# A change to a kernel

A Trainium2 kernel in raw Bass. Each change is traced through the code before it is run; then its result is given, and at the end why.

## The inputs

From the reference program:

~~~python
D_MODEL = 1024
BATCH = 1
SEQ = 256
DEPTH = 2
N_EVEN = (DEPTH + 1) // 2
N_ODD = DEPTH // 2
D_FF = 2816
RMS_EPS = 1e-6
ROPE_THETA = 10000.0
GLA_HEADS = 4
GLA_DK = 64
GLA_DV = 128
GLA_GATE_RANK = 16
GLA_GATE_TAU = 16.0
GLA_CHUNK = 64
POOL_WINDOWS = (2, 4, 8, 16)
POOL_GROUPS = 4
POOL_GROUP_DIM = 128
POOL_DIM = POOL_GROUPS * POOL_GROUP_DIM
ATT_HEADS = 8
ATT_KV_HEADS = 2
ATT_HEAD_DIM = 128
IDX_HEADS = 4
IDX_DIM = 64
TOPK_MAX = 256
Q_BLOCK = 128
EVEN_SIZES = (GLA_HEADS * GLA_DK, GLA_HEADS * GLA_DK, GLA_HEADS * GLA_DV, GLA_HEADS * GLA_DV, GLA_GATE_RANK, POOL_DIM)
EVEN_IN = sum(EVEN_SIZES)
EVEN_SPLITS = tuple(int(s) for s in np.cumsum(EVEN_SIZES)[:-1])
EVEN_MIX = GLA_HEADS * GLA_DV + POOL_DIM
ODD_SIZES = (ATT_HEADS * ATT_HEAD_DIM, ATT_KV_HEADS * ATT_HEAD_DIM, ATT_KV_HEADS * ATT_HEAD_DIM, IDX_HEADS * IDX_DIM, IDX_DIM, IDX_HEADS)
ODD_IN = sum(ODD_SIZES)
ODD_SPLITS = tuple(int(s) for s in np.cumsum(ODD_SIZES)[:-1])
DEPTH_2 = 1
def setup_inputs(seed=0):
    out = dict(first_inputs(seed))
    for name, value in second_inputs(seed + 1).items():
        if name != "x":
            out[name + "_2"] = value
    return out
def setup_inputs(seed=0):
    import zlib
    import numpy as np
    out = dict(_drawn_inputs(seed))
    spreads = {}
    factors = {'ffn2_norm': 3.265,
     'gla_out_norm': 3.535,
     'pool_scale': 2.679,
     'ffn1_norm_2': 6.562,
     'mix_norm_2': 8.0,
     'mla_q_lat_norm_2': 8.0,
     'mla_kv_lat_norm_2': 8.0,
     'mla_q_nope_gain_2': 8.0,
     'mla_q_rope_gain_2': 8.0,
     'mla_k_nope_gain_2': 8.0,
     'mla_k_rope_gain_2': 8.0,
     'fox_q_gain_2': 8.0,
     'fox_k_gain_2': 8.0,
     'b_gate_2': 37.188,
     'ffn2_norm_2': 7.416}
    for name, (base, spread) in spreads.items():
        noise = np.random.default_rng([zlib.crc32(name.encode()), seed]).standard_normal(out[name].shape)
        drawn = base * np.exp(spread * noise) if base else spread * noise
        out[name] = __import__('jax').numpy.asarray(drawn.astype(out[name].dtype))
    for name, factor in factors.items():
        out[name] = (out[name] * factor).astype(out[name].dtype)
    return out
~~~

## The kernel

This version passes the check below. Parts that the changes do not touch are left out, as marked.

~~~python
from contextlib import ExitStack
import numpy as np
import concourse.bass as bass
from concourse import mybir
ALU = mybir.AluOpType
ACT = mybir.ActivationFunctionType
AX = mybir.AxisListType.X
F32 = mybir.dt.float32
F32R = mybir.dt.float32r
I32 = mybir.dt.int32
D = 1024
FF = 2816
# ... lines 13 to 19 left out
def constants():
    t = np.arange(128)
    ident = np.eye(128, dtype=np.float32)
    masks = [np.tile(np.eye(128, dtype=np.int32), (1, 2))]
    for s in LEVELS:
        i = t[(t // s) % 2 == 1]
        m = (t[:, None] // (2 * s) == i[None, :] // (2 * s)) & ((t[:, None] // s) % 2 == 0)
        masks.append(np.tile(m.astype(np.int32), (1, 2)))
    masks = np.ascontiguousarray(np.concatenate(masks, axis=1))
# ... lines 29 to 49 left out
    return {"c_ident": ident, "c_masks": masks, "c_win0": win0, "c_win1": win1,
# ... lines 51 to 53 left out
        self.sem, self.step, self.count, self.at, self.known = sem, step, 0, {}, False
    def mark(self, *names):
        self.count += self.step
        for n in names:
            assert self.at.get(n) == (self.count if self.known else None), n
            self.at[n] = self.count
        return self.sem
# ... lines 61 to 69 left out
    def wait_ge(self, sem, value):
        if self.seen.get(sem.name, 0) < value:
            self.seen[sem.name] = value
            self.e.wait_ge(sem, value)
class Counting:
    def op(self, *args, **kwargs):
        return self
    matmul = transpose = copy = mul = activation = tensor_tensor = tensor_scalar = tensor_copy = op
# ... lines 78 to 85 left out
        self.act, self.key, self.k_off, self.at = act, key, k_off, {}
# ... lines 87 to 90 left out
class Ffn:
    def __init__(self, name, x, gate, g0, up, u0, down, XT):
        self.name, self.x = name, x
        chunks = [(c, min(512, FF - c)) for c in range(0, FF, 512)]
        self.g = [Job(f"{name}g{i}", gate, full_blocks(D), [(g0 + c, n)], XT, ("xt", x)) for i, (c, n) in enumerate(chunks)]
        self.u = [Job(f"{name}u{i}", up, full_blocks(D), [(u0 + c, n)], XT, ("xt", x)) for i, (c, n) in enumerate(chunks)]
        self.d = [Job(f"{name}d{i}", down, full_blocks(FF), [(512 * i, 512)], None, (name, "ht")) for i in range(2)]
    def order(self):
        g, u = self.g, self.u
        o = [(g[0], 0), (u[0], 0), (g[0], 1), (u[0], 1)]
        for c in range(1, 6):
            o += [(g[c], 0), (g[c], 1), (u[c], 0), (u[c], 1)]
        return o + [(d, i) for d in self.d for i in range(6)]
# ... lines 104 to 111 left out
def both(job):
    return [(job, i) for i in range(len(job.blocks))]
def bc(ap, dim, n):
    a = ap.unsqueeze(dim)
    shape = list(a.shape)
    shape[dim] = n
    return a.broadcast_to(shape)
def program(nc, T, out):
    with ExitStack() as ctx:
# ... lines 121 to 124 left out
        ps = ctx.enter_context(nc.psum_tensor("ps", [128, 8, 512], F32))
# ... lines 126 to 137 left out
        s_turn = signal("s_turn")
        s_act = signal("s_act")
        s_dve = signal("s_dve")
# ... lines 141 to 146 left out
        X = sb("X", [128, 2, D])
        XT = Turned(sb("xt_hi", [128, 8, 256], F32R), sb("xt_lo", [128, 8, 256], F32R))
# ... lines 149 to 158 left out
        RS = sb("RS", [128, 2])
# ... lines 160 to 163 left out
        def col_jobs(name, w, K, ranges, act, key):
            return [Job(f"{name}{i}", w, full_blocks(K), [r] if isinstance(r, tuple) else r, act, key)
                    for i, r in enumerate(ranges)]
        wi1, wo1, wi2, wo2 = (T[n] for n in ("ffn1_wi", "ffn1_wo", "ffn2_wi", "ffn2_wo"))
        a1 = Ffn("a1", "in", wi1[0], 0, wi1[0], FF, wo1[0], XT)
        a2 = Ffn("a2", "gla", wi2[0], 0, wi2[0], FF, wo2[0], XT)
        b1 = Ffn("b1", "a2", wi1[1], 0, wi1[1], FF, wo1[1], XT)
# ... lines 171 to 178 stand in the diff
        di, dk, dq0, dq1, dv = col_jobs("dsa", T["odd_w_in"][0], D,
                                        [(1536, 324), (1024, 256), (0, 512), (512, 512), (1280, 256)], XT, ("xt", "b1"))
        d_out = col_jobs("dsa_out", T["odd_w_out"][0], D, [(0, 512), (512, 512)], YT, ("yt", "dsa"))
        lat, fq, fk, fv, *gate2 = col_jobs("mla", T["w_in_2"][0], D, [[(0, 352), (1888, 8)], (352, 512), (864, 512), (1376, 512)]
                                           + [(1896 + 512 * i, 512) for i in range(4)], XT, ("xt", "c1"))
        qb = [Job(f"qb{i}", T["mla_w_qb_2"][0], [(0, 2, (128, 64))], [c], YT, ("yt", "lat")) for i, c in enumerate([(0, 512), (512, 256)])]
        kvb = [Job(f"kvb{i}", T["mla_w_kvb_2"][0], [(0, 1, 128)], [(512 * i, 512)], YT, ("yt", "lat"), 2) for i in range(2)]
        bm = col_jobs("bm", T["w_branch_mla_2"][0], 512, [(0, 512), (512, 512)], YT, ("yt", "mla"))
        bf = col_jobs("bf", T["w_branch_fox_2"][0], 512, [(0, 512), (512, 512)], YT, ("yt", "fox"))
        for j in bf:
            j.k_off = 4
# ... lines 190 to 196 stand in the diff
                + together(lat, fq) + both(fk) + [(fv, 0), (qb[0], 0), (fv, 1), (qb[1], 0)]
                + [(gate2[0], 0), (kvb[0], 0), (gate2[0], 1), (kvb[1], 0)] + both(gate2[1]) + both(gate2[2]) + both(gate2[3])
                + [(bf[0], 0), (bf[1], 0), (bm[0], 0), (bm[1], 0)] + together(*c_out) + c2.order())
        for v, (job, i) in enumerate(plan):
            job.at[i] = v
        def pieces(v):
            job, i = plan[v]
# ... lines 204 to 208 left out
        class Pair:
            def __init__(self, name):
                i = pair_of[name]
                self.ap = ps[:, 2 * i:2 * i + 2, :]
                self.flat = self.ap.rearrange("p b n -> p (b n)")
        gcols, at = {}, 0
# ... lines 215 to 232 left out
        for name, src, n in gain_rows:
# ... lines 234 to 252 left out
        gains_of = {"in": lambda kt: G0[:, kt:kt + 1], "a1": lambda kt: gain("mx", kt), "gla": lambda kt: gain("f2", kt),
# ... lines 254 to 272 left out
        with ExitStack() as sc:
            a1.room(lambda *a: sb(*a, c=sc))
        early.close()
        with ExitStack() as sc:
            masks = sb("g_masks", [128, 1152], I32, sc)
# ... lines 278 to 282 left out
            AL = sb("g_al", [128, 2, 16], F32, sc)
            ALT = sb("g_alt", [16, 256], F32, sc)
            QK = sb("g_qk", [128, 2, 512], F32, sc)
# ... lines 286 to 288 left out
            gQT = sb("g_qt", [128, 2, 256], F32, sc)
            gKT = sb("g_kt", [128, 2, 256], F32, sc)
# ... lines 291 to 295 left out
            Kx = sb("g_kx", [128, 2, 2, 256], F32, sc)
            Qx = sb("g_qx", [128, 2, 2, 128], F32, sc)
            ST = sb("g_st", [128, 4, 2, 128], F32, sc)
            STX = sb("g_stx", [128, 4, 128], F32, sc)
# ... lines 300 to 327 left out
        final_gain = sb("final_gain", [128, D], F32, fin)
# ... lines 329 to 333 left out
        with ExitStack() as sc:
# ... lines 335 to 338 left out
            FQ = sb("m_fq", [128, 2, 512], F32, sc)
            FK = sb("m_fk", [128, 2, 512], F32, sc)
# ... lines 341 to 357 left out
        def rope_parts(x, heads, f0, step, f, spare, tt):
            cos, sin, nsin = (bc(trig[:, tt, i, f0:f0 + step * (f - 1) + 1:step], 1, heads) for i in range(3))
# ... lines 360 to 368 left out
        before_rs = {"in": None, "a1": "in", "gla": "a1", "a2": "gla", "b1": "a2", "dsa": "b1", "b2": "dsa",
                     "fin": "b2", "c1": "fin", "mla": "c1"}
        def sync(e):
            q = Waits(e)
            def load(v):
                job, i = plan[v]
# ... lines 375 to 378 left out
                if isinstance(nr, tuple):
                    (c0, wd), = job.cols
                    for j, n in enumerate(nr):
                        e.dma_start(raw[0:n, v % RAW, j * wd:(j + 1) * wd], job.w[k0 + 128 * j:k0 + 128 * j + n, c0:c0 + wd]).then_inc(
# ... lines 383 to 386 left out
                for c0, n in job.cols:
                    src = job.w[k0:k0 + nk * nr, c0:c0 + n].rearrange("(k p) n -> p k n", p=nr)
                    e.dma_start(slot[:, :, at:at + n], src).then_inc(s.mark((v, c0), *([v] if at + n == job.width else [])), 16)
                    at += n
            def load_first():
                job, _ = plan[0]
                c0, n = job.cols[0]
                for j in range(4):
                    e.dma_start(raw[:, 0, j * n:(j + 1) * n], job.w[128 * j:128 * j + 128, c0:c0 + n]).then_inc(s_first[j].mark(0), 16)
# ... lines 396 to 407 left out
            for name, src, n in gain_rows:
                g = gcols[name]
                e.dma_start(rows[g:g + n, 0:src.shape[1]], src).then_inc(s_rows.mark(name), 16)
            for c in (64, 72):
                e.dma_start(rows[n_rows - 1:n_rows, c:c + 8], T["fox_b_f_2"]).then_inc(s_rows.mark(*(["all"] if c == 72 else [])), 16)
            for v in range(3, len(plan)):
# ... lines 414 to 420 left out
        def tensor(e):
            q = Waits(e)
            idle = [(0, ()), (1, ()), (2, ()), (3, ())]
            def take(name):
                i, emptied = idle.pop(0)
                for mark in emptied:
                    q.wait_ge(*mark)
                pair_of[name] = i
                return Pair(name)
            def give(name, *emptied):
                idle.append((pair_of[name], emptied))
            def steps(job, i, j0=0, j1=4):
                v = job.at[i]
                k0, nk, _ = job.blocks[i]
                pair = take(job.name) if i == 0 and j0 == 0 else Pair(job.name)
                wd, end = job.width, i == len(job.blocks) - 1
                order = [(j, tt) for j in range(j0, min(j1, nk)) for tt in range(2)]
                if v == len(plan) - 1:
                    order = [(j, tt) for tt in range(2) for j in range(nk)]
                for j, tt in order:
                    kt, n = k0 // 128 + j + job.k_off, job.rows(i, j)
                    q.wait_ge(*s_dve[job.key, kt])
                    q.wait_ge(*s_lo[v, j])
                    hi_w, lo_w = (w[0:n, v % SPLIT, j * wd:(j + 1) * wd] for w in (whi, wlo))
                    h, l = (a[0:n, kt, 128 * tt:128 * tt + 128] for a in (job.act.hi, job.act.lo))
                    o = pair.ap[:, tt, 0:wd]
                    e.matmul(o, h, hi_w, start=i == 0 and j == 0, stop=False)
                    e.matmul(o, h, lo_w, start=False, stop=False)
                    t = e.matmul(o, l, hi_w, start=False, stop=end and j == nk - 1)
                    if j == nk - 1:
                        t.then_inc(s_mm.mark((v, tt), *([(job.name, tt)] if end else [])), 1)
            def turn(name, sources, key, kt0):
                pair = take(name)
# ... lines 454 to 459 left out
            def turn_x(x, n):
                q.wait_ge(*(s_x[n]["x"] if x == "in" else s_dve["x", x, n, 1]))
                turn(("xt", x, n), [[X[:, tt, (4 * n + b) * 128:(4 * n + b + 1) * 128] for tt in range(2)] for b in range(4)], ("xt", x), 4 * n)
            def ffn(f):
                name, g, u, d = f.name, f.g, f.u, f.d
                def flip(c):
                    pair = take(("h", name, c))
# ... lines 467 to 482 left out
                for c in range(1, 6):
# ... lines 484 to 486 left out
                    if f is a1 and c == 3:
# ... lines 488 to 490 left out
                    if f is a1 and c == 2:
# ... lines 492 to 511 left out
            def gain_turn():
                pair = take("gains")
# ... lines 514 to 516 left out
            def position_turn():
                pair = take("pos")
# ... lines 519 to 521 left out
            def scores(at, g, queries, keys, scale_rows):
                name = at.name
                p1, p0 = take((name, "s", g, 1)), take((name, "s", g, 0))
# ... lines 525 to 534 left out
            def probabilities(at, g, i):
                name = at.name
                a, b = take((name, "p", g, 0)), take((name, "p", g, 1))
# ... lines 538 to 548 left out
            def values(at, g, v, width, key, kt0):
                name = at.name
                pair = take((name, "v", g))
# ... lines 552 to 560 left out
                give((name, "v", g), s_dve[key, kt0 + 4 // per - 1])
            def gla():
                def decays():
                    pair = take("alt")
                    q.wait_ge(*s_act["al"])
                    for tt in range(2):
# ... lines 567 to 572 stand in the diff
                    for hp in range(2):
                        t = e.matmul(pair.ap[:, hp, 0:256], gw[:, 128 * hp:128 * hp + 128], ALT[:, :], start=True, stop=True)
                    t.then_inc(s_turn.mark("z"), 1)
# ... lines 576 to 582 stand in the diff
                                            QK[:, tt, 128 * c:128 * c + 128], ident[:, :])
                    t.then_inc(s_turn.mark("qkt"), 1)
                    give("qkt", s_act["gqt"], s_dve["gkt"])
                def diagonal():
                    pair = take(("lv", 0))
                    q.wait_ge(*s_act["gqt"])
                    q.wait_ge(*s_dve["gkt"])
                    for r in range(2):
                        for hp in range(2):
                            for tt in range(2):
                                p, tk = slice(64 * r, 64 * r + 64), slice(128 * tt, 128 * tt + 128)
                                c0 = 512 * r + 256 * hp + 128 * tt
                                t = e.matmul(pair.flat[:, c0:c0 + 128], gKT[p, hp, tk], gQT[p, hp, tk], start=True, stop=True)
                    t.then_inc(s_turn.mark(("lv", 0)), 1)
# ... lines 597 to 616 stand in the diff
                    for g in range(4):
                        o = pair.flat[:, 256 * g:256 * g + 256]
                        e.matmul(o, U[:, 0, 128 * g:128 * g + 128], win0[:, g, :], start=True, stop=False)
                        t = e.matmul(o[:, 128:256], U[:, 1, 128 * g:128 * g + 128], win1[:, g, :], start=False, stop=True)
                    t.then_inc(s_turn.mark("pools"), 1)
                    give("pools", s_act["pt"])
                def pool_mix():
                    pair = take("mixp")
                    q.wait_ge(*s_act["pt"])
                    for g in range(4):
                        t = e.matmul(pair.flat[:, 256 * g:256 * g + 256], pw[:, g, :], PT[:, g, :], start=True, stop=True)
                    t.then_inc(s_turn.mark("mixp"), 1)
# ... lines 629 to 642 stand in the diff
                diagonal()
                steps(gv, 0, 1)
                level(1)
                level(2)
                pools()
                steps(gv, 1)
                level(3)
                level(4)
                pool_mix()
                give(gv.name, s_act["gv"])
# ... lines 653 to 662 stand in the diff
                for tt in range(2):
                    for h in range(4):
                        hh = (h % 2) * 2 + h // 2
                        c = slice(128 * h, 128 * h + 128)
                        o = pair.ap[:, tt, c]
                        t = e.matmul(o, ST[:, hh, tt, :], V[:, tt, c], start=True, stop=tt == 0)
                        if tt == 1:
                            t = e.matmul(o, STX[:, hh, :], V[:, 0, c], start=False, stop=True)
                    t.then_inc(s_turn.mark(("go", tt)), 1)
                give("go", s_dve["O"])
                steps(g_out[0], 0)
                steps(g_out[1], 0, 0, 2)
                q.wait_ge(*s_dve["O"])
                turn("got", [[O[:, tt, 128 * h:128 * h + 128] for tt in range(2)] for h in range(4)], ("yt", "gla"), 0)
                steps(g_out[1], 0, 2)
                steps(g_out[0], 1)
                give(g_out[0].name, s_dve["x", "gla", 0, 1])
                steps(g_out[1], 1, 0, 3)
                turn_x("gla", 0)
                steps(g_out[1], 1, 3)
                give(g_out[1].name, s_dve["x", "gla", 1, 1])
            def dsa():
                def index_turn():
                    a, b = take("iq"), take("ik")
# ... lines 687 to 697 left out
                def index_scores():
                    p1, p0 = take(("is", 1)), take(("is", 0))
# ... lines 700 to 708 left out
                def key_turn():
                    pair = take("dkt")
# ... lines 711 to 717 left out
                def query_turn(n):
                    pair = take(("dqt", n))
# ... lines 720 to 722 left out
                    for h in range(4):
                        for tt in range(2):
                            c0 = 512 * n + 128 * h
                            t = e.transpose(pair.flat[:, 256 * h + 128 * tt:256 * h + 128 * tt + 128], dQ[:, tt, c0:c0 + 128], ident[:, :])
# ... lines 727 to 778 left out
            def mla():
                def lat_turn():
                    q.wait_ge(*s_act["lat"])
                    turn("latt", [[LAT[:, tt, c:c + n] for tt in range(2)] for c, n in ((0, 128), (128, 64), (192, 128))], ("yt", "lat"), 0)
                    pair = take("ft")
# ... lines 784 to 788 left out
                def head_turn(name, buf, at_, n, g):
                    pair = take(name)
                    for h in range(4):
                        for tt in range(2):
                            c0 = at_(4 * g + h)
                            t = e.transpose(pair.flat[0:n, 256 * h + 128 * tt:256 * h + 128 * tt + 128], buf[:, tt, c0:c0 + n], ident[:, :])
# ... lines 795 to 810 left out
                def rope_key_turn():
                    pair = take("krt")
# ... lines 813 to 912 left out
            def mixed_turn(n):
                q.wait_ge(*s_dve["mixed", n])
                src = (FQ, FK)[n]
                turn(("mixt", n), [[src[:, tt, 128 * b:128 * b + 128] for tt in range(2)] for b in range(4)], ("xt", "mixed"), 4 * n)
            q.wait_ge(*s_const["all"])
            pair = take("g0")
# ... lines 919 to 921 left out
            ffn(a1)
            gla()
# ... lines 924 to 930 left out
        def scalar(e):
            q = Waits(e)
            at_unit = [0]
            def unit():
                v = at_unit[0]
                at_unit[0] += 1
                if v < len(plan):
                    for js, n, c in pieces(v):
                        high(v, js, n, c)
# ... lines 940 to 944 left out
            def turned(name, act, kt0, gains, rows=(128,) * 4):
                pair = Pair(name)
                q.wait_ge(*s_turn[name])
                for b in range(0, len(rows), 2):
                    for i in range(b, min(b + 2, len(rows))):
                        n = rows[i]
                        t = e.mul(act.hi[0:n, kt0 + i, :], pair.flat[0:n, 256 * i:256 * i + 256], 1.0 if gains is None else gains(i)[0:n, :])
                    t.then_inc(s_act.mark((name, "hi", b)), 1)
            def turn_x(x, n):
                q.wait_ge(*s_dve["g0" if x == "in" else "gains"])
                turned(("xt", x, n), XT, 4 * n, lambda i: gains_of[x](4 * n + i))
# ... lines 956 to 963 left out
            def scaled(name, dst, job, rs, lo=0, hi=None):
                q.wait_ge(*s_mm[job.name, 1])
                pair = Pair(job.name)
                for tt in range(2):
                    t = e.mul(dst(tt), pair.ap[:, tt, lo:hi or job.width], rs[:, tt:tt + 1])
                t.then_inc(s_act.mark(name), 1)
            def ffn(f):
                name, g, u = f.name, f.g, f.u
                def silus(c):
                    s, w = c % 2, g[c].width
                    pair = Pair(g[c].name)
# ... lines 975 to 978 left out
                    for tt in range(2):
                        e.activation(f.SG[:, s, tt, 0:w], pair.ap[:, tt, 0:w], ACT.Silu,
                                     scale=RS[:, tt:tt + 1]).then_inc(s_act.mark(("silu", name, c, tt)), 1)
                def flip(c):
                    nq = g[c].width // 128
                    pair = Pair(("h", name, c))
# ... lines 985 to 991 left out
                if f is a1:
# ... lines 993 to 1000 left out
                for c in range(1, 6):
# ... lines 1002 to 1004 left out
                    if f is a1 and c == 3:
# ... lines 1006 to 1037 left out
            def probabilities(at, g, before=None):
# ... lines 1039 to 1042 left out
                e.copy(at.P0[:, :, :], Pair((name, "p", g, 0)).flat.rearrange("p (h t) -> p h t", h=4)).then_inc(s_act.mark((name, "P0", g)), 1)
            def gla():
                def level_weights(lv):
                    s, w = (LEVELS + [128])[lv - 1], lv % 2
                    dv = Df[:, w, :, :].rearrange("p h (n w) -> p (h n) w", w=2 * s)
                    ev = Ex[:, w, :, :].rearrange("p h (n w) -> p (h n) w", w=2 * s)
                    q.wait_ge(*s_dve["df", lv])
                    if lv > 2:
                        q.wait_ge(*s_pool["qx", lv - 2])
                    e.activation(ev[:, :, 0:s], dv[:, :, 0:s], ACT.Exp, scale=-1.0).then_inc(s_act.mark(("ex", lv, 0)), 1)
                    e.activation(ev[:, :, s:2 * s], dv[:, :, s:2 * s], ACT.Exp).then_inc(s_act.mark(("ex", lv, 1)), 1)
                unit()
                turn_x("a1", 1)
                unit()
# ... lines 1057 to 1071 stand in the diff
                scaled("gu", lambda tt: U[:, tt, :], gu, RS)
                unit()
                level_weights(3)
                level_weights(4)
                q.wait_ge(*s_turn["pools"])
                e.copy(PT[:, :, :], Pair("pools").flat.rearrange("p (g t) -> p g t", g=4)).then_inc(s_act.mark("pt"), 1)
# ... lines 1078 to 1081 left out
                scaled("gv", lambda tt: V[:, tt, :], gv, RS)
# ... lines 1083 to 1086 left out
                scaled("gg", lambda tt: GA[:, tt, :], gg, RS)
                q.wait_ge(*s_act["gg"])
# ... lines 1089 to 1091 left out
                pair = Pair("go")
                for i in range(8):
# ... lines 1094 to 1096 left out
                    q.wait_ge(*s_act["gsq", i - 4] if i >= 4 else s_act["sq", "a1", 1, 1])
# ... lines 1098 to 1102 left out
                squares("gla", 0)
                unit()
                turn_x("gla", 0)
                squares("gla", 1)
            def dsa():
                def query_turn(n):
                    q.wait_ge(*s_turn["dqt", n])
                    e.copy(dQT[:, 4 * n:4 * n + 4, :], Pair(("dqt", n)).flat.rearrange("p (h t) -> p h t", h=4)).then_inc(s_act.mark(("dqt", n)), 1)
# ... lines 1111 to 1115 left out
                scaled("di", lambda tt: Iq[:, tt, :], di, RS)
                unit()
                scaled("dk", lambda tt: dK[:, tt, :], dk, RS)
                unit()
                q.wait_ge(*s_turn["iq"])
                e.copy(QIT[:, :, :], Pair("iq").flat[0:64, :].rearrange("p (h t) -> p h t", h=4)).then_inc(s_act.mark("qit"), 1)
                q.wait_ge(*s_turn["ik"])
                e.copy(KIT[:, :], Pair("ik").flat[0:64, 0:256]).then_inc(s_act.mark("kit"), 1)
                for tt, dst in ((1, R1), (0, R0)):
                    w = 128 * (tt + 1)
                    q.wait_ge(*s_turn["is", tt])
                    e.activation(dst[:, :, :], Pair(("is", tt)).flat[:, 0:4 * w].rearrange("p (h s) -> p h s", h=4),
# ... lines 1128 to 1130 left out
                e.copy(dKT[:, :, :], Pair("dkt").flat[:, 0:512].rearrange("p (g t) -> p g t", g=2)).then_inc(s_act.mark("dkt"), 1)
                scaled(("dq", 0), lambda tt: dQ[:, tt, 0:512], dq0, RS)
                unit()
                unit()
                scaled(("dq", 1), lambda tt: dQ[:, tt, 512:1024], dq1, RS)
# ... lines 1136 to 1139 left out
                scaled("dv", lambda tt: dV[:, tt, :], dv, RS)
# ... lines 1141 to 1153 left out
            def mla():
# ... lines 1155 to 1164 left out
                def fox_turn(g):
                    for name, dst, scale in (("fxq", mQT, 0.125), ("fxk", mKT, gain("fxg", 0, 64))):
                        q.wait_ge(*s_turn[name, g])
                        e.mul(dst[0:64, 4 * g:4 * g + 4, :], Pair((name, g)).flat[0:64, :].rearrange("p (h t) -> p h t", h=4),
                              scale).then_inc(s_act.mark((name, g)), 1)
                def mla_turn(g):
                    q.wait_ge(*s_turn["m_", "s", ("f", 1), 0])
                    q.wait_ge(*s_turn["mq", g])
                    e.copy(mQT[:, 4 * g:4 * g + 4, :], Pair(("mq", g)).flat[0:96, :].rearrange("p (h t) -> p h t", h=4)).then_inc(s_act.mark(("mq", g)), 1)
                    q.wait_ge(*s_turn["mk", g])
                    e.mul(mKT[0:64, 4 * g:4 * g + 4, :], Pair(("mk", g)).flat[0:64, :].rearrange("p (h t) -> p h t", h=4),
# ... lines 1176 to 1182 left out
                scaled("lat", lambda tt: LAT[:, tt, :], lat, RS)
                scaled("fq", lambda tt: FQ[:, tt, :], fq, RS)
                q.wait_ge(*s_act["lat"])
                for tt in range(2):
                    for i, (c0, n) in enumerate(((0, 192), (192, 128), (320, 32))):
                        q.wait_ge(*s_act.now())
                        e.activation(junk[:, 0:n], LAT[:, tt, c0:c0 + n], ACT.Square,
# ... lines 1190 to 1194 left out
                scaled("fk", lambda tt: FK[:, tt, :], fk, RS)
# ... lines 1196 to 1203 left out
                scaled(("qf", 0), lambda tt: QF[:, tt, 0:512], qb[0], r_lat)
                unit()
                scaled("fv", lambda tt: FV[:, tt, :], fv, RS)
                unit()
                fox_turn(0)
                scaled(("qf", 1), lambda tt: QF[:, tt, 512:768], qb[1], r_lat)
# ... lines 1210 to 1214 left out
                scaled(("kv", 0), lambda tt: KVF[:, tt, 0:512], kvb[0], r_lat[:, 2:4])
# ... lines 1216 to 1219 left out
                scaled(("kv", 1), lambda tt: KVF[:, tt, 512:1024], kvb[1], r_lat[:, 2:4])
# ... lines 1221 to 1229 left out
                e.copy(mKT[64:96, :, :], bc(Pair("krt").ap[64:96, 0, 0:256], 1, 8)).then_inc(s_act.mark("krt"), 1)
# ... lines 1231 to 1250 left out
                turned(("mixt", 0), XT, 0, None)
                unit()
                unit()
                turned(("mixt", 1), XT, 4, None)
# ... lines 1255 to 1260 left out
            pcs = pieces(0)
            high(0, *pcs[0])
            at_unit[0] = 1
            turn_x("in", 0)
            for p in pcs[1:]:
                high(0, *p)
            unit()
            ffn(a1)
            gla()
# ... lines 1270 to 1276 left out
        def vector(e):
# ... lines 1278 to 1282 left out
            def unit():
                v = at_unit[0]
                at_unit[0] += 1
                if v < len(plan):
                    ps_ = pieces(v)
                    for p in ps_:
                        low(v, *p, done=p is ps_[-1])
            def low(v, js, n, c, done):
                q.wait_ge(*s_hi[v, js[0]])
                e.tensor_tensor(wlo[0:n, v % SPLIT, c], raw[0:n, v % RAW, c], whi[0:n, v % SPLIT, c].bitcast(F32),
                                ALU.subtract).then_inc(s_lo.mark(*[(v, j) for j in js], *([(v, "all")] if done else [])), 1)
            def turned(name, key, act, kt0, gains, rows=(128,) * 4):
                pair = Pair(name)
                for b in range(0, len(rows), 2):
                    q.wait_ge(*s_act[name, "hi", b])
                    for i in range(b, min(b + 2, len(rows))):
                        n = rows[i]
                        src, h, l = pair.flat[0:n, 256 * i:256 * i + 256], act.hi[0:n, kt0 + i, :], act.lo[0:n, kt0 + i, :]
                        if gains is None:
                            t = e.tensor_tensor(l, src, h.bitcast(F32), ALU.subtract)
                        else:
                            t = e.scalar_tensor_tensor(l, src, gains(i)[0:n, :], h.bitcast(F32), ALU.mult, ALU.subtract)
                        t.then_inc(s_dve.mark((key, kt0 + i)), 1)
            def turn_x(x, n):
                turned(("xt", x, n), ("xt", x), XT, 4 * n, lambda i: gains_of[x](4 * n + i))
            def rsqrt(src, n, scales, dst, name):
                v, a, b, y = nv[:, 0:n], na[:, 0:n], nb[:, 0:n], ny[:, 0:n]
                q.wait_ge(*norm_done[0])
                for c, m, s in scales:
                    e.tensor_scalar(nv[:, c:c + m], src[:, c:c + m], s, EPS, ALU.mult, ALU.add).then_inc(s_dve.mark(), 1)
# ... lines 1313 to 1326 left out
            def row_scale(x, dst, name):
# ... lines 1328 to 1332 left out
                rsqrt(ssum[:, :], 2, [(0, 2, 1.0 / D)], dst[:, :], name)
            def add_to_x(version, n, job, scale, turned_x, squared):
                pair = Pair(job.name)
                q.wait_ge(*s_turn["xt", turned_x, n])
# ... lines 1337 to 1341 left out
            def ffn(f, rs=None):
                name, g, u, d = f.name, f.g, f.u, f.d
                rs = rs or f.x
                def combine(c):
                    s, w = c % 2, g[c].width
                    pair = Pair(u[c].name)
# ... lines 1348 to 1350 left out
                    for tt in range(2):
                        q.wait_ge(*s_act["silu", name, c, tt])
                        e.scalar_tensor_tensor(f.H[:, s, tt, 0:w], pair.ap[:, tt, 0:w], RS[:, tt:tt + 1], f.SG[:, s, tt, 0:w],
                                               ALU.mult, ALU.mult).then_inc(s_dve.mark(("H", name, c, tt)), 1)
                def flip(c):
                    nq = g[c].width // 128
                    pair = Pair(("h", name, c))
                    for tt in range(2):
                        q.wait_ge(*s_act["hh", name, c, tt])
                        hh, ll = (a[:, 4 * c:4 * c + nq, 128 * tt:128 * tt + 128] for a in (f.hT.hi, f.hT.lo))
                        src = pair.ap[:, tt, 0:128 * nq].rearrange("p (q t) -> p q t", q=nq)
                        names = [((name, "ht"), 4 * c + i) for i in range(nq)] if tt == 1 else []
                        e.tensor_tensor(ll, src, hh.bitcast(F32), ALU.subtract).then_inc(s_dve.mark(*names), 1)
# ... lines 1364 to 1366 left out
                if f is a1:
                    row_scale("in", RS, ("rs", "in"))
# ... lines 1369 to 1375 left out
                for c in range(1, 6):
# ... lines 1377 to 1379 left out
                    if f is a1 and c == 3:
# ... lines 1381 to 1383 left out
                    if f is a1 and c == 2:
# ... lines 1385 to 1397 left out
                if f is not c2 and f is not b2:
                    row_scale(name, RS, ("rs", name))
            def second_scale():
                row_scale("b2", RF, "rf")
                q.wait_ge(*s_mix["fin"])
                for m in range(2):
                    q.wait_ge(*s_turn["xt", "b2", m])
# ... lines 1405 to 1409 left out
            def third_scale():
                row_scale("fin", RS, "rs_fin")
                after_mine()
                e.tensor_tensor(RS[:, :], RS[:, :], RF[:, :], ALU.mult).then_inc(s_dve.mark(("rs", "b2")), 1)
            def all_gains():
                q.wait_ge(*s_turn["gains"])
                e.tensor_copy(G[:, 0:n_rows], Pair("gains").ap[:, 0, 0:n_rows]).then_inc(s_dve.mark(), 1)
# ... lines 1417 to 1420 left out
            def rotation_tables():
# ... lines 1422 to 1424 left out
                e.tensor_copy(pos[:, :], Pair("pos").flat[:, 0:4]).then_inc(s_dve.mark("pos"), 1)
# ... lines 1426 to 1456 left out
            def rotate(x, heads, f0, step, f, spare, tt, name):
# ... lines 1458 to 1460 left out
                for dst, src, table in parts:
                    e.tensor_tensor(dst, src, table, ALU.mult).then_inc(s_dve.mark(), 1)
                after_mine()
                e.tensor_tensor(x, a, b, ALU.add).then_inc(s_dve.mark(name), 1)
            def logits(at, g, i, scale, over, before=None):
                name = at.name
                for tt in (1, 0):
# ... lines 1468 to 1472 left out
                    src = Pair((name, "s", g, tt)).flat[:, 0:4 * w].rearrange("p (h s) -> p h s", h=4)
                    e.scalar_tensor_tensor(L, src, scale, bc(over[:, tt, 0:w], 1, 4), ALU.mult, ALU.add).then_inc(s_dve.mark((name, "L", g, tt)), 1)
# ... lines 1475 to 1487 left out
            def probabilities(at, g, before=None):
# ... lines 1489 to 1492 left out
                e.tensor_copy(at.P1[:, :, :], Pair((name, "p", g, 1)).flat[:, 0:512].rearrange("p (h t) -> p h t", h=4)).then_inc(s_dve.mark((name, "P1", g)), 1)
            def gla():
                def level_in(lv):
                    s, w = (LEVELS + [128])[lv - 1], lv % 2
                    n = 256 // s
                    bv = B[:, :, :].rearrange("p h (n w) -> p (h n) w", w=2 * s)
                    dv_ = Df[:, w, :, :].rearrange("p h (n w) -> p (h n) w", w=2 * s)
                    if lv > 2:
                        q.wait_ge(*s_act["ex", lv - 2, 1])
# ... lines 1502 to 1513 stand in the diff
                        e.copy_predicated(ST[:, :, :, :].rearrange("p h a i -> p h (a i)"), m, src).then_inc(s_dve.mark(("picked", 0)), 1)
                        return
# ... lines 1516 to 1522 stand in the diff
                    e.copy_predicated(o, mm, sr).then_inc(s_dve.mark(("picked", lv)), 1)
                unit()
                turn_x("a1", 1)
                unit()
                unit()
                unit()
# ... lines 1529 to 1534 stand in the diff
                                    ALU.add).then_inc(s_dve.mark(*(["z"] if hp else [])), 1)
                log_sigmoid(Z[:, :, :], E[:, :, :], 1.0 / 16.0, "z")
                q.wait_ge(*s_pool["ones"])
# ... lines 1538 to 1545 stand in the diff
                unit()
                place(0)
                place(1)
                level_in(3)
                place(2)
                level_in(4)
                unit()
                place(3)
                level_in(5)
                place(4)
                level_in(6)
                turned("mixp", ("yt", "gla"), YT, 4, lambda i: gain("psc", i))
                unit()
                place(5)
# ... lines 1560 to 1568 stand in the diff
                for tt in range(2):
                    for h in range(4):
                        c = slice(128 * h, 128 * h + 128)
                        e.scalar_tensor_tensor(O[:, tt, c], Pair("go").ap[:, tt, c], r8[:, 4 * tt + h:4 * tt + h + 1], GA[:, tt, c],
                                               ALU.mult, ALU.mult).then_inc(s_dve.mark(*(["O"] if (tt, h) == (1, 3) else [])), 1)
                unit()
                unit()
                turned("got", ("yt", "gla"), YT, 0, lambda i: gain("gon", i))
                unit()
                add_to_x("gla", 0, g_out[0], 1.0, "a1", "a1")
                unit()
                turn_x("gla", 0)
                add_to_x("gla", 1, g_out[1], 1.0, "a1", "a1")
                row_scale("gla", RS, ("rs", "gla"))
            def dsa():
# ... lines 1584 to 1652 left out
                row_scale("dsa", RS, ("rs", "dsa"))
            def mla():
                def head_norm(name, on_pool):
                    views = norm_views[name]
                    for i, x in enumerate(views):
                        n = x.shape[2]
                        src = norm_room[i % 2][:, 0:8 * n].rearrange("p (h n) -> p h n", h=8)
                        q.wait_ge(*s_act["hnsq", name, i])
                        q.wait_ge(*norm_done[0])
                        e.tensor_reduce(s24[:, 8 * i:8 * i + 8], src, AX, ALU.add).then_inc(s_dve.mark(("hns", name, i)), 1)
# ... lines 1663 to 1672 left out
                def gate(i):
                    pair = Pair(gate2[i].name)
                    q.wait_ge(*s_mm[gate2[i].name, 1])
                    q.wait_ge(*s_gate["all"])
                    for tt in range(2):
                        x = SG[:, tt, 512 * i:512 * i + 512]
                        e.scalar_tensor_tensor(x, pair.ap[:, tt, :], RS[:, tt:tt + 1], x, ALU.mult, ALU.add).then_inc(
# ... lines 1680 to 1704 left out
                e.tensor_scalar(C[64:80, 0, :], Pair("ft").ap[64:80, 1, 0:256], G[64:80, gcols["bff"]:gcols["bff"] + 1], None,
# ... lines 1706 to 1750 left out
                for n in range(2):
# ... lines 1752 to 1756 left out
                    for tt in range(2):
                        e.tensor_tensor(mixed[n][:, tt, :], Pair(bf[n].name).ap[:, tt, :], SG[:, tt, 1024 + 512 * n:1536 + 512 * n],
                                        ALU.mult).then_inc(s_dve.mark(*([("mixf", n)] if tt else [])), 1)
                for n in range(2):
                    unit()
                    if n:
                        turned(("mixt", 0), ("xt", "mixed"), XT, 0, None)
                    q.wait_ge(*s_mm[bm[n].name, 1])
                    q.wait_ge(*s_act["sig", 0])
                    for tt in range(2):
                        gs = SG[:, tt, 512 * n:512 * n + 512]
                        e.tensor_tensor(gs, Pair(bm[n].name).ap[:, tt, :], gs, ALU.mult).then_inc(s_dve.mark(*([("gated", n)] if tt else [])), 1)
# ... lines 1769 to 1772 left out
                turned(("mixt", 1), ("xt", "mixed"), XT, 4, None)
                unit()
                add_to_x("mla", 0, c_out[0], 1.0, "c1", "c1")
                unit()
                turn_x("mla", 0)
                add_to_x("mla", 1, c_out[1], 1.0, "c1", "c1")
# ... lines 1779 to 1787 stand in the diff
                low(0, *p, done=p is pcs[-1])
            at_unit[0] = 1
            unit()
            ffn(a1)
            gla()
# ... lines 1793 to 1799 left out
        def gpsimd(e):
# ... lines 1801 to 1803 left out
            def rotate(x, heads, f0, step, f, spare, tt, name):
# ... lines 1805 to 1808 left out
                for dst, src, table in parts:
                    e.tensor_tensor(dst, src, table, ALU.mult).then_inc(s_pool.mark(), 1)
# ... lines 1811 to 1816 left out
            def gla():
                phase_done(a1)
                e.dma_start(masks[:, :], T["c_masks"]).then_inc(s_mix.mark(), 16)
# ... lines 1820 to 1822 left out
                e.dma_start(gw[:, :], T["gla_gate_w"][0]).then_inc(s_mix.mark("gla"), 16)
                e.memset(ST[:, :, :, :], 0.0).then_inc(s_pool.mark("st"), 1)
                e.memset(Kx[:, :, :, :], 0.0).then_inc(s_pool.mark("kx0"), 1)
                e.memset(ones[:, :], 1.0).then_inc(s_pool.mark("ones"), 1)
                for lv in range(1, 9):
                    s, w = (LEVELS + [128])[lv - 1], lv % 2
                    ev = Ex[:, w, :, :].rearrange("p h (n w) -> p (h n) w", w=2 * s)
                    kv = Kx[:, w, :, :].rearrange("p h (n w) -> p (h n) w", w=2 * s)
                    kt = gKT[:, :, :].rearrange("p h (n w) -> p (h n) w", w=2 * s)
                    qt = gQT[:, :, :].rearrange("p h (n w) -> p (h n) w", w=2 * s)
                    qx = Qx[:, w, :, :].rearrange("p h (n w) -> p (h n) w", w=s)
                    q.wait_ge(*s_act["ex", lv, 0])
                    q.wait_ge(*s_dve["gkt"])
                    if lv > 2:
                        q.wait_ge(*s_turn["lv", lv - 2])
                    else:
                        q.wait_ge(*s_pool["kx0"])
                    e.tensor_tensor(kv[:, :, 0:s], kt[:, :, 0:s], ev[:, :, 0:s], ALU.mult).then_inc(s_pool.mark(("kx", lv)), 1)
                    q.wait_ge(*s_act["ex", lv, 1])
                    e.tensor_tensor(qx, qt[:, :, s:2 * s], ev[:, :, s:2 * s], ALU.mult).then_inc(s_pool.mark(("qx", lv)), 1)
# ... lines 1843 to 1851 left out
            def mla():
# ... lines 1853 to 1883 left out
                for tt, x in enumerate(head_views(QF, 96, 64, 96)):
                    after_mine()
                    e.tensor_tensor(x, x, bc(rope_gain[:, 0, :], 1, 8), ALU.mult).then_inc(s_pool.mark(), 1)
# ... lines 1887 to 1893 left out
            gla()
# ... lines 1895 to 1920 left out
_INS = ["x", "positions", "ffn1_norm", "ffn1_wi", "ffn1_wo", "mix_norm", "ffn2_norm", "ffn2_wi", "ffn2_wo", "even_w_in",
# ... lines 1922 to 1931 left out
    arrays, T = {}, {}
# ... lines 1933 to 1942 left out
~~~

## The check

Each version is built for the chip and then run in the instruction-level simulator with its race detector on. The run must end, and the outputs must be finite and agree with the reference within bounds. A version can fail by a data race, a semaphore race, a deadlock, NaN or inf, wrong values, a read of memory that it has not written, or a refusal by the build. The simulator fills memory that was never written with NaN and refuses most reads of bytes that still belong to an earlier tile.

## Change 1, to the kernel above

~~~diff
--- before.py
+++ after.py
@@ -171,8 +171,8 @@
         b2 = Ffn("b2", "dsa", wi2[1], 0, wi2[1], FF, wo2[1], XT)
         c1 = Ffn("c1", "b2", T["ffn1_w_gate_2"][0], 0, T["ffn1_w_up_2"][0], 0, T["ffn1_w_down_2"][0], XT)
         c2 = Ffn("c2", "mla", T["ffn2_w_gate_2"][0], 0, T["ffn2_w_up_2"][0], 0, T["ffn2_w_down_2"][0], XT)
-        ga, gqk, gu, gv, gg = col_jobs("gla", T["even_w_in"][0], D,
-                                       [(1536, 16), (0, 512), (1552, 512), (512, 512), (1024, 512)], XT, ("xt", "a1"))
+        ga, gk, gu, gv, gg = col_jobs("gla", T["even_w_in"][0], D,
+                                      [[(1536, 16), (0, 256)], (256, 256), (1552, 512), (512, 512), (1024, 512)], XT, ("xt", "a1"))
         g_out = col_jobs("gla_out", T["even_w_out"][0], D, [(0, 512), (512, 512)], YT, ("yt", "gla"))
         for j in g_out:
             j.blocks = [(512, 4, 128), (0, 4, 128)]
@@ -190,7 +190,7 @@
         c_out = col_jobs("c_out", T["w_o_2"][0], D, [(0, 512), (512, 512)], XT, ("xt", "mixed"))
         def together(a, b):
             return [(a, 0), (b, 0), (a, 1), (b, 1)]
-        plan = (a1.order() + together(ga, gqk) + both(gu) + both(gv) + both(gg) + together(*g_out)
+        plan = (a1.order() + together(ga, gk) + both(gu) + both(gv) + both(gg) + together(*g_out)
                 + a2.order() + b1.order()
                 + together(di, dk) + both(dq0) + both(dq1) + both(dv) + together(*d_out)
                 + b2.order() + c1.order()
@@ -567,6 +567,7 @@
                         t = e.transpose(pair.flat[0:16, 128 * tt:128 * tt + 128], AL[:, tt, :], ident[:, :])
                     t.then_inc(s_turn.mark("alt"), 1)
                     give("alt", s_dve["alt"])
+                    flips()
                     pair = take("z")
                     q.wait_ge(*s_dve["alt"])
                     q.wait_ge(*s_mix["gla"])
@@ -576,7 +577,7 @@
                     give("z", s_dve["z"])
                 def flips():
                     pair = take("qkt")
-                    q.wait_ge(*s_act["qk"])
+                    q.wait_ge(*s_act["gk"])
                     for c in range(4):
                         for tt in range(2):
                             t = e.transpose(pair.flat[:, 256 * c + 128 * tt:256 * c + 128 * tt + 128],
@@ -597,20 +598,23 @@
                     give(("lv", 0), s_dve["picked", 0])
                 def level(lv):
                     w = lv % 2
-                    pair = take(("lv", lv))
+                    name = ("lvs", (lv + 1) // 2)
+                    pair = take(name) if w else Pair(name)
+                    bank = pair.ap[:, 1 - w, :]
                     q.wait_ge(*s_pool["qx", lv])
                     for r in range(2):
                         for hp in range(2):
                             p = slice(64 * r, 64 * r + 64)
-                            c0 = 512 * r + 256 * hp
+                            c0 = 256 * r + 128 * hp
                             if lv == 8:
-                                t = e.matmul(pair.flat[:, c0:c0 + 128], Kx[p, w, hp, 0:128], Qx[p, w, hp, :], start=True, stop=True)
+                                t = e.matmul(bank[:, c0:c0 + 128], Kx[p, w, hp, 0:128], Qx[p, w, hp, :], start=True, stop=True)
                                 continue
                             for tt in range(2):
-                                t = e.matmul(pair.flat[:, c0 + 64 * tt:c0 + 64 * tt + 64], Kx[p, w, hp, 128 * tt:128 * tt + 128],
+                                t = e.matmul(bank[:, c0 + 64 * tt:c0 + 64 * tt + 64], Kx[p, w, hp, 128 * tt:128 * tt + 128],
                                              Qx[p, w, hp, 64 * tt:64 * tt + 64], start=True, stop=True)
                     t.then_inc(s_turn.mark(("lv", lv)), 1)
-                    give(("lv", lv), s_dve["picked", lv])
+                    if w == 0:
+                        give(name, s_dve["picked", lv])
                 def pools():
                     pair = take("pools")
                     q.wait_ge(*s_act["gu"])
@@ -629,14 +633,13 @@
                     give("mixp", s_dve[("yt", "gla"), 7])
                 steps(ga, 0)
                 turn_x("a1", 1)
-                steps(gqk, 0)
+                steps(gk, 0)
                 steps(ga, 1)
-                steps(gqk, 1)
-                give(ga.name, s_act["al"])
-                give(gqk.name, s_act["qk"])
+                steps(gk, 1)
+                give(ga.name, s_act["gq"])
+                give(gk.name, s_act["gk"])
                 steps(gu, 0)
                 decays()
-                flips()
                 steps(gu, 1)
                 give(gu.name, s_act["gu"])
                 steps(gv, 0, 0, 1)
@@ -653,10 +656,11 @@
                 steps(gg, 0)
                 level(5)
                 level(6)
-                steps(gg, 1)
-                give(gg.name, s_act["gg"])
+                steps(gg, 1, 0, 3)
                 level(7)
                 level(8)
+                steps(gg, 1, 3)
+                give(gg.name, s_act["gg"])
                 pair = take("go")
                 q.wait_ge(*s_act["gv"])
                 q.wait_ge(*s_dve["picked", 8])
@@ -1057,15 +1061,16 @@
                 unit()
                 unit()
                 q.wait_ge(*s_dve["rs", "a1"])
-                scaled("al", lambda tt: AL[:, tt, :], ga, RS)
-                scaled("qk", lambda tt: QK[:, tt, :], gqk, RS)
-                unit()
+                scaled("al", lambda tt: AL[:, tt, :], ga, RS, 0, 16)
+                scaled("gq", lambda tt: QK[:, tt, 0:256], ga, RS, 16)
+                scaled("gk", lambda tt: QK[:, tt, 256:512], gk, RS)
+                unit()
+                q.wait_ge(*s_turn["qkt"])
+                e.mul(gQT[:, :, :], Pair("qkt").flat[:, 0:512].rearrange("p (h t) -> p h t", h=2), 0.125).then_inc(s_act.mark("gqt"), 1)
                 q.wait_ge(*s_dve["zabs"])
                 e.activation(E[:, :, :], E[:, :, :], ACT.Exp, scale=-1.0).then_inc(s_act.mark("zexp"), 1)
                 q.wait_ge(*s_act["zexp"])
                 e.activation(E[:, :, :], E[:, :, :], ACT.Ln, bias=1.0).then_inc(s_act.mark("zln"), 1)
-                q.wait_ge(*s_turn["qkt"])
-                e.mul(gQT[:, :, :], Pair("qkt").flat[:, 0:512].rearrange("p (h t) -> p h t", h=2), 0.125).then_inc(s_act.mark("gqt"), 1)
                 level_weights(1)
                 level_weights(2)
                 unit()
@@ -1502,12 +1507,15 @@
                     q.wait_ge(*s_dve["b"])
                     e.tensor_tensor(dv_, bv, bv[:, :, s - 1:s].broadcast_to([128, n, 2 * s]), ALU.subtract).then_inc(s_dve.mark(("df", lv)), 1)
                 def place(lv):
-                    src = Pair(("lv", lv)).flat.rearrange("p (h n) -> p h n", h=4)
+                    if lv == 0:
+                        src = Pair(("lv", 0)).flat.rearrange("p (h n) -> p h n", h=4)
+                    else:
+                        src = Pair(("lvs", (lv + 1) // 2)).ap[:, 1 - lv % 2, :].rearrange("p (h n) -> p h n", h=4)
                     q.wait_ge(*s_turn["lv", lv])
                     if lv == 8:
-                        e.tensor_copy(STX[:, :, :], src[:, :, 0:128]).then_inc(s_dve.mark(("picked", 8)), 1)
+                        e.tensor_copy(STX[:, :, :], src).then_inc(s_dve.mark(("picked", 8)), 1)
                         return
-                    m = bc(masks[:, 256 * lv if lv == 0 else 256 + 128 * (lv - 1):256 + 128 * lv], 1, 4)
+                    m = bc(masks[:, 0:256] if lv == 0 else masks[:, 128 + 128 * lv:256 + 128 * lv], 1, 4)
                     if lv == 0:
                         q.wait_ge(*s_mix["gla"])
                         q.wait_ge(*s_pool["st"])
@@ -1516,7 +1524,7 @@
                     s = LEVELS[lv - 1]
                     o = ST[:, :, :, :].rearrange("p h a (n b c) -> p h (a n) b c", b=2, c=s)[:, :, :, 1, :]
                     mm = m.rearrange("p h (n c) -> p h n c", c=s)
-                    sr = src[:, :, 0:128].rearrange("p h (n c) -> p h n c", c=s)
+                    sr = src.rearrange("p h (n c) -> p h n c", c=s)
                     if s == 1:
                         o, mm, sr = o[:, :, :, 0], mm[:, :, :, 0], sr[:, :, :, 0]
                     q.wait_ge(*s_dve["picked", lv - 1])
@@ -1529,6 +1537,8 @@
                 unit()
                 q.wait_ge(*s_turn["alt"])
                 e.tensor_copy(ALT[:, :], Pair("alt").flat[0:16, 0:256]).then_inc(s_dve.mark("alt"), 1)
+                q.wait_ge(*s_turn["qkt"])
+                e.tensor_copy(gKT[:, :, :], Pair("qkt").flat[:, 512:1024].rearrange("p (h t) -> p h t", h=2)).then_inc(s_dve.mark("gkt"), 1)
                 q.wait_ge(*s_turn["z"])
                 for hp in range(2):
                     e.tensor_scalar(Z[:, hp, :], Pair("z").ap[:, hp, 0:256], gain("gb", hp), None,
@@ -1538,8 +1548,6 @@
                 after_mine()
                 for hp in range(2):
                     e.tensor_tensor_scan(B[:, hp, :], ones[:, :], Z[:, hp, :], 0.0, ALU.mult, ALU.add).then_inc(s_dve.mark(*(["b"] if hp else [])), 1)
-                q.wait_ge(*s_turn["qkt"])
-                e.tensor_copy(gKT[:, :, :], Pair("qkt").flat[:, 512:1024].rearrange("p (h t) -> p h t", h=2)).then_inc(s_dve.mark("gkt"), 1)
                 level_in(1)
                 level_in(2)
                 unit()
@@ -1560,9 +1568,9 @@
                 level_in(7)
                 place(6)
                 level_in(8)
-                unit()
                 place(7)
                 place(8)
+                unit()
                 q.wait_ge(*s_act["gsq", 7])
                 rsqrt(s8[:, :], 8, [(0, 8, 1.0 / 128)], r8[:, :], "r8")
                 after_mine()
@@ -1779,9 +1787,9 @@
                 row_scale("mla", RS, ("rs", "mla"))
             e.memset(rows[:, :], 0.0).then_inc(s_dve.mark("rows"), 1)
             pcs = pieces(0)
-            low(0, *pcs[0], done=False)
             q.wait_ge(*s_turn["g0"])
             e.tensor_copy(G0[:, :], Pair("g0").ap[:, 0, 0:8]).then_inc(s_dve.mark("g0"), 1)
+            low(0, *pcs[0], done=False)
             after_mine()
             turn_x("in", 0)
             for p in pcs[1:]:
~~~

### Trace

1. Hunks in order.
- Jobs: `ga` becomes a two-range job `[(1536, 16), (0, 256)]`, width 272; `gk` is (256, 256); `gqk` goes.
- Plan: `together(ga, gk)`, same length.
- `decays`: `flips()` sits between the "alt" and "z" pairs.
- `flips` waits on `s_act["gk"]`.
- `level`: two levels share one PSUM pair `("lvs", (lv + 1) // 2)`, odd in bank 0, even in bank 1, 512 columns each; `give` after the even level only.
- `gla` on the tensor queue: new gives; the last slice of `gg` block 1 moves behind `level(8)`.
- Scalar: "al", "gq", "gk" marks; the `gQT` evacuation goes ahead of the exponentials.
- Vector: `place` reads the shared pairs; the mask index is rewritten; `gKT` is copied before "z"; one `unit()` goes behind `place(8)`; the first `low(0, ...)` goes behind the `G0` copy.

2. Column split. Does each byte of QK get the right source? In `ga`, raw columns 0:16 hold weight columns 1536:1552, and 16:272 hold 0:256. `scaled("al", ..., ga, RS, 0, 16)` takes 0:16; `scaled("gq", ..., ga, RS, 16)` has `hi` None, so 16:272, exactly 256 columns into `QK[:, tt, 0:256]`. `gk` fills 256:512. The old single job put weight columns 0:512 into QK 0:512, so the contents match. The output `pair.ap[:, tt, 0:272]` fits a 512-column bank, and 4 * 272 = 1088 columns per slot stay below the 2048 of a 512-wide job. The list form passes through `col_jobs` unchanged, and the loader loops `for c0, n in job.cols`, marking `v` at the last range. `pieces` and the waits in `high` are left out; `lat` is another job with two ranges.

3. QK read. `flips` reads all of QK after `s_act["gk"]`. Scalar issues "al", "gq", "gk" on one counting semaphore; the Trainium skill says the ScalarE queue is strict FIFO, and the wait value counts the increments of all earlier operations too. The pair of `ga` is given with "gq", the later of its two readers. Closed.

4. Pair rotation. Could a take wait on something behind it? Call the idle pairs at the give of `gk` [p, x, a, k], with a from `ga` and k from `gk`. `gu` takes p, "alt" x, "qkt" a (wait "gq"), "z" k (wait "gk"). After `gu` is given: [x: alt, a: gqt and gkt, k: z, p: gu]. `gv` takes x, level 0 takes a, ("lvs", 1) takes k, "pools" takes p. ("lvs", 2) takes a, waiting on picked 0; "mixp" takes k, waiting on picked 2; `gg` takes p, waiting on "pt". ("lvs", 3) takes a, waiting on picked 4; ("lvs", 4) takes k, waiting on the mixp evacuation `s_dve[("yt", "gla"), 7]`; "go" takes x, waiting on "gv". Vector runs place 0, 1, 2, 3, 4, then the mixp evacuation, then place 5 to 8, so each awaited mark precedes the work needing the new pair. No cycle here.

5. The new sharing. Level 1 takes the pair and writes bank 0 (`1 - w` = 0); level 2 uses `Pair(name)` and writes bank 1 while Vector may still read bank 0. The Trainium skill gives a collision per bank and quadrant, so different banks may be accessed together. The pair goes back on picked 2, and `place(2)` waits on `s_dve["picked", 1]`, so both readers are done. Levels 3/4 and 5/6 repeat this; `place(8)` does not wait on picked 7, but the wait value of picked 8 counts the increment of `place(7)` too.
Four or eight `start=True` matmuls hit one bank. Each is a complete one-matmul group on its own columns; the skill says `first_mm` clears bits, not data, so earlier columns stay readable.

6. Indices. `c0 = 256 * r + 128 * hp` places head index 2r + hp at block 2r + hp of 128; the rearrange with h=4 recovers it. Before, the stride was 256 with 0:128 sliced, so the heads match. At lv = 8 each block holds 128 columns and `src` is [128, 4, 128], equal to STX. Mask at lv = 1: old 256:384, new 128 + 128 = 256 to 384; at lv = 7: 1024:1152, the end of `masks`. Level 0 keeps 0:256. Equal.

7. Reordered evacuations. Does "qkt" ahead of "z" block anything? Tensor: alt transposes, then flips (needs "gk"), then z (needs ALT). Vector copies ALT, then waits on "qkt", then on "z". Scalar waits on "qkt" after "gk", then on "zabs". "qkt" depends on neither ALT nor zabs, so the chain is acyclic. Scalar reads flat 0:512 (bank 0) and Vector 512:1024 (bank 1), so no collision. `gKT` now precedes "b", and Pool and `diagonal` still wait on "gkt" under the same name.

8. The moved Vector `unit()`. Could `steps(gg, 1, 0, 3)` need weights made by it? `a1.order()` has 4 + 20 + 12 = 36 entries, so `ga` is 36 and 38, `gk` 37 and 39, `gu` 40 and 41, `gv` 42 and 43, `gg` 44 and 45, `g_out` 46 to 49. Vector's units in `gla` number fourteen, and the moved one is the tenth. If the first were v = 36, the tenth would be 45, namely `gg` block 1; then `place(7)` would wait on level 7, which stands behind `steps(gg, 1, 0, 3)`, which would wait on that unit: a deadlock.

9. The phase needs settling. Before `ffn(a1)` Vector has done v = 0 and v = 1 (`at_unit[0] = 1`, then `unit()`), two ahead. The phase has 14 units for 14 entries, keeping any lead it starts with. If the feed-forward holds 36 units, `gla` starts at 38 and the tenth unit is 47, the first block of `g_out[1]`, consumed only after "go". The guard `if v < len(plan)` also fits a lead. Lines 1364 to 1397 are left out, so the count is an inference.

10. The opposite direction under that lead: v = 47 overwrites the split slot of an earlier entry. If SPLIT is 2 (its definition is not printed), that is v = 45, whose last slice now ends after level 8. On Scalar, the matching `high(47)` must follow `level_weights(8)`. Lines 1078 to 1086 are left out; they would have to hold the unit before the later level weights for a hang. This stays an open risk.

11. Split accumulation of `gg`. `steps(gg, 1, 0, 3)` issues j 0 to 2 and marks nothing; `steps(gg, 1, 3)` issues j = 3 with stop and the `s_mm` mark. The levels between write other pairs, so the `gg` bits survive. "gg" is scaled after its own `s_mm`.

12. Start of Vector. The `G0` copy now precedes `low(0, ...)`; `low` increments `s_lo`, while `after_mine()` still stands between the copy and the `gains` read in `turn_x("in", 0)`. The g0 turn does not need `wlo`. Closed.

13. Weighing. No definite fault is found. The riskiest new access is level 2 writing beside the read of level 1, closed by `pair.ap[:, 1 - w, :]` and the give on the even picked mark. The remaining doubt is a deadlock through Scalar's unprinted units, which is possible but not shown. The forecast is a pass.

Verdict before the run: it passes the check (chance of passing: 80 in 100).

### Result

The version failed with a data race.

~~~text
PsumBankConflict: PSUM bank conflict (core 0): PE WRITE(ps) and the earlier PE WRITE(ps) both use PSUM bank 4, partitions 0-31, and nothing orders them: the earlier instruction is PE instruction #1111 and engine PE is only synchronized with PE instructions through #1051. PSUM collision: two Tensor Engine matmuls from different row tiles (stationary operands at SBUF partitions 0 and 64, tiling mode 64x128) write the same PSUM bank quadrant (partitions 0-127 and 0-127) without ordering. The PE array runs different row tiles of one tiling mode concurrently; on trn2 this is NRT error 1004 (PSUM_COLLISION) at 4 or more fp32 columns per matmul and silently wrong sums at 1-2 columns.
Prior Instruction I-1853 :  PE Matmult out=[dt.float32@ps_set+2240:[[4096, 128], [1, 64]]] in=[dt.float32@g_qx_set+448:[[512, 64], [1, 64]], dt.float32@g_kx_set+896:[[1024, 64], [1, 128]]] start_tensor_calc=True stop_tensor_calc=True tile_size=(64, 128) tile_position=(0, 0) 
Current Instruction I-1854 :  PE Matmult out=[dt.float32@ps_set+2304:[[4096, 128], [1, 64]]] in=[dt.float32@g_qx_set+33024:[[512, 64], [1, 64]], dt.float32@g_kx_set+66048:[[1024, 64], [1, 128]]] start_tensor_calc=True stop_tensor_calc=True tile_size=(64, 128) tile_position=(64, 0) 
~~~

## Trying a fix

The message names two PE writes of level 1. The earlier, I-1853, writes `ps` at 2240: bank 4 (start 2048), column 192, so r = 0, hp = 1, tt = 1, from partition 0. The current one, I-1854, writes 2304: column 256, so r = 1, hp = 0, tt = 0, from partition 64. PE is synchronized with itself only through #1051, while the earlier write is #1111. The old `c0 = 512 * r + 256 * hp` gave each row tile its own bank; `c0 = 256 * r + 128 * hp` with one `bank` per level puts both in one. Step 5 checked only readers and bits. A repair must complete the r = 0 matmuls before r = 1 starts. A PE wait on the last one's own mark does so for all eight levels, including 8, and keeps Vector's read in the other bank; splitting banks by r would need waits on Vector. `diagonal` still uses `512 * r`.

~~~diff
--- before.py
+++ after.py
@@ -613,4 +613,7 @@
                                 t = e.matmul(bank[:, c0 + 64 * tt:c0 + 64 * tt + 64], Kx[p, w, hp, 128 * tt:128 * tt + 128],
                                              Qx[p, w, hp, 64 * tt:64 * tt + 64], start=True, stop=True)
+                        if r == 0:
+                            t.then_inc(s_turn.mark(("lv", lv, "r0")), 1)
+                            q.wait_ge(*s_turn["lv", lv, "r0"])
                     t.then_inc(s_turn.mark(("lv", lv)), 1)
                     if w == 0:
~~~

The wait follows the last r = 0 matmul and names its completion, so no r = 1 write of a level can overlap an r = 0 write in its bank. The awaited work is already issued, so no new cycle arises. Eight added marks shift later `s_turn` counts, which are looked up by name. Level 8's `continue` leaves only the inner loop, so its mark is made too. The main risk is the deadlock through Scalar's unprinted units, possibly hidden until now. Chance of passing: 84 in 100.

The patched version passed the check.

The run confirms that the wait between the r = 0 and r = 1 matmuls clears the race and that no deadlock was hidden; the patched version was not run on a chip. The patch cures the fault. It gives up overlap of the two row tiles within a level and keeps the sharing. "The message names two PE writes of level 1" is inferred: its offsets fit level 7 too. "A repair must complete the r = 0 matmuls before r = 1 starts" is too strict: the wait is needed only while both row tiles write one bank quadrant, and giving each row tile its own bank would also remove the race.

## Why change 1 failed

The deciding rule is in the message and the Trainium skill's PSUM page: different row tiles may not write one bank quadrant at once, even in disjoint columns. Queue order does not separate them. Before the change, `512 * r` gave each row tile its own bank. A chip would be harmed: the skill measured error 1004 at four or more columns, and these write 64 (not run).

The trace in hindsight. Step 5 failed. It stated "Four or eight `start=True` matmuls hit one bank" and tested only `has_written` bits and Vector's read against the other level's write. It never asked whether matmuls on one queue need ordering among themselves in PSUM. The printed `p = slice(64 * r, 64 * r + 64)` beside the removed `512 * r` was enough to raise that question.

Step 6 checked the same change of `c0` only as a layout and found the heads equal, which is true but leaves the bank unexamined. Step 13 therefore named the wrong riskiest access: the conflict is within one level.

Step 10 left a possible hang through the moved `unit()` open; the patch does not touch that place, and the patched version passed with it. The recounts of 36 entries, of the tenth of fourteen Vector units and of the mask indices hold.

To carry over. When a change packs matmul outputs more tightly in PSUM, list for each bank the start partitions of the stationary operands that write it; operands at partitions 0 and 64 with 64 rows each are different row tiles, and where such matmuls of one tiling mode write the same quadrant of a bank they need separate banks or quadrants, or a wait or an explicit drain between them, even on one queue.
